# A change to a kernel

A Trainium2 kernel in Tile. Each change is traced through the code before it is run; then its result is given, and at the end why.

## The inputs

From the reference program:

~~~python
D_MODEL = 2048
BATCH = 1
SEQ = 256
DEPTH = 2
CHUNK = 64
Q_BLOCK = 128
D_MIX = D_MODEL
D_ATT = D_MIX // 2
D_SSM = D_MIX - D_ATT
N_HEADS = 8
HEAD_DV = D_ATT // N_HEADS
HEAD_DK = HEAD_DV // 2
SSM_GROUP = 16
N_GROUPS = D_SSM // SSM_GROUP
STATE = 64
N_BUCKETS = 32
MAX_DISTANCE = 128
EPS = 1e-6
NEG_INF = -1e30
D_IN = 4 * D_ATT + 2 * D_SSM
kernel_name = "hybrid_diffattn_s5_parallel_heads"
_drawn_inputs = setup_inputs
def setup_inputs(seed: int = 0) -> dict:
    key = jax.random.key(seed)
    ks = jax.random.split(key, 20)
    f32 = jnp.float32
    nrm = lambda k, shape, s: jax.random.normal(k, shape, f32) * s
    x = jax.random.normal(ks[0], (BATCH, SEQ, D_MODEL), f32)
    rel_bias = nrm(ks[1], (N_BUCKETS, N_HEADS), 0.1)
    pre_norm_g = 1.0 + nrm(ks[2], (DEPTH, D_MODEL), 0.02)
    post_norm_g = 1.0 + nrm(ks[3], (DEPTH, D_MODEL), 0.02)
    w_in = nrm(ks[4], (DEPTH, D_MODEL, D_IN), D_MODEL ** -0.5)
    lambda_q1 = nrm(ks[5], (DEPTH, HEAD_DK), 0.1)
    lambda_k1 = nrm(ks[6], (DEPTH, HEAD_DK), 0.1)
    lambda_q2 = nrm(ks[7], (DEPTH, HEAD_DK), 0.1)
    lambda_k2 = nrm(ks[8], (DEPTH, HEAD_DK), 0.1)
    subln_g = 1.0 + nrm(ks[9], (DEPTH, HEAD_DV), 0.02)
    ssm_a_re = -0.5 + nrm(ks[10], (DEPTH, N_GROUPS, STATE), 0.01)
    ssm_a_im = (math.pi * jnp.arange(STATE, dtype=f32))[None, None, :] + nrm(ks[11], (DEPTH, N_GROUPS, STATE), 0.01)
    ssm_log_dt = jax.random.uniform(ks[12], (DEPTH, N_GROUPS), f32, math.log(1e-3), math.log(1e-1))
    ssm_b_re = nrm(ks[13], (DEPTH, N_GROUPS, STATE, SSM_GROUP), (2 * SSM_GROUP) ** -0.5)
    ssm_b_im = nrm(ks[14], (DEPTH, N_GROUPS, STATE, SSM_GROUP), (2 * SSM_GROUP) ** -0.5)
    ssm_c_re = nrm(ks[15], (DEPTH, N_GROUPS, SSM_GROUP, STATE), (2 * STATE) ** -0.5)
    ssm_c_im = nrm(ks[16], (DEPTH, N_GROUPS, SSM_GROUP, STATE), (2 * STATE) ** -0.5)
    ssm_d = nrm(ks[17], (DEPTH, D_SSM), 1.0)
    w_glu = nrm(ks[18], (DEPTH, D_SSM, 2 * D_SSM), D_SSM ** -0.5)
    w_out = nrm(ks[19], (DEPTH, D_MIX, D_MODEL), D_MIX ** -0.5)
    return {"x": x, "rel_bias": rel_bias, "pre_norm_g": pre_norm_g, "post_norm_g": post_norm_g,
            "w_in": w_in, "lambda_q1": lambda_q1, "lambda_k1": lambda_k1,
            "lambda_q2": lambda_q2, "lambda_k2": lambda_k2, "subln_g": subln_g,
            "ssm_a_re": ssm_a_re, "ssm_a_im": ssm_a_im, "ssm_log_dt": ssm_log_dt,
            "ssm_b_re": ssm_b_re, "ssm_b_im": ssm_b_im, "ssm_c_re": ssm_c_re,
            "ssm_c_im": ssm_c_im, "ssm_d": ssm_d, "w_glu": w_glu, "w_out": w_out}
def setup_inputs(seed=0):
    import zlib
    import numpy as np
    out = dict(_drawn_inputs(seed))
    spreads = {}
    factors = {'subln_g': 2.802,
     'ssm_a_re': 8.0,
     'ssm_b_re': 3.039,
     'ssm_b_im': 3.097,
     'ssm_c_re': 3.063,
     'ssm_c_im': 3.01}
    for name, (base, spread) in spreads.items():
        noise = np.random.default_rng([zlib.crc32(name.encode()), seed]).standard_normal(out[name].shape)
        drawn = base * np.exp(spread * noise) if base else spread * noise
        out[name] = __import__('jax').numpy.asarray(drawn.astype(out[name].dtype))
    for name, factor in factors.items():
        out[name] = (out[name] * factor).astype(out[name].dtype)
    return out
~~~

## The kernel

This version passes the check below.

~~~python
import math
from collections import deque
from contextlib import ExitStack
import concourse.bass as bass
import concourse.tile as tile
from concourse import mybir
from concourse._compat import with_exitstack
from concourse.masks import make_identity
F32 = mybir.dt.float32
F32R = mybir.dt.float32r
I32 = mybir.dt.int32
AF = mybir.ActivationFunctionType
ALU = mybir.AluOpType
AX = mybir.AxisListType
DEPTH = 2
D = 2048
HEADS = 8
NPAIR = 32
EPS = 1e-6
NEG = -1e30
MAGIC = 12582912.0
SC = 70
Y0 = 81
YS = 3
GELU_C = math.sqrt(2.0 / math.pi)
BUCKET_STARTS = [0, 1, 2, 3, 4, 5, 6, 7, 8, 12, 16, 23, 32, 46, 64, 91]
COL = {"q": 0, "k": 1024, "v": 2048, "za": 3072, "u": 4096, "zs": 5120}
@with_exitstack
def hybrid_trunk(ctx: ExitStack, tc, x, rel_bias, pre_norm_g, post_norm_g, w_in, lambda_q1, lambda_k1,
                 lambda_q2, lambda_k2, subln_g, ssm_a_re, ssm_a_im, ssm_log_dt, ssm_b_re, ssm_b_im,
                 ssm_c_re, ssm_c_im, ssm_d, w_glu, w_out, onehot, out):
    nc = tc.nc
    V, A, P, G, SY = nc.vector, nc.scalar, nc.tensor, nc.gpsimd, nc.sync
    cp = ctx.enter_context(tc.tile_pool(name="cp", bufs=1))
    rp = ctx.enter_context(tc.tile_pool(name="rp", bufs=1))
    wp = ctx.enter_context(tc.tile_pool(name="wp", bufs=5))
    sp = ctx.enter_context(tc.tile_pool(name="sp", bufs=3))
    tp = ctx.enter_context(tc.tile_pool(name="tp", bufs=3))
    t5 = ctx.enter_context(tc.tile_pool(name="t5", bufs=2))
    ty = ctx.enter_context(tc.tile_pool(name="ty", bufs=1))
    scp = ctx.enter_context(tc.tile_pool(name="sc", bufs=1))
    st = ctx.enter_context(tc.tile_pool(name="st", bufs=2))
    pa = ctx.enter_context(tc.tile_pool(name="pa", bufs=4, space=bass.MemoryType.PSUM))
    pb = ctx.enter_context(tc.tile_pool(name="pb", bufs=4, space=bass.MemoryType.PSUM))
    dp = ctx.enter_context(tc.tile_pool(name="dp", bufs=1, space=bass.MemoryType.DRAM))
    def R(i, name, dt=F32):
        return rp.tile([128, 2048], dt, tag=f"r{i}", name=name)
    def side(name):
        return pb.tile([128, 512], F32, tag="side", name=name)
    def acc(name):
        return pa.tile([128, 512], F32, tag="acc", name=name)
    def tmp(name):
        return tp.tile([128, 256], F32, tag="tmp", name=name)
    def tmp5(name):
        return t5.tile([128, 512], F32, tag="tmp5", name=name)
    load = [0.0]
    pload = [0.0]
    def tpose(o, i, idn):
        P.transpose(o, i, idn)
        pload[0] += 0.85 * i.shape[0]
    def cost(o):
        n = 1
        for d in o.shape[1:]:
            n *= d
        load[0] += 68 + n / 0.96
        return 68 + n / 0.96
    def mm4(o, l, r, start, stop):
        n, m = r.shape[-1], l.shape[-1]
        pload[0] += max(4 * n, 512) / 2.4 / (128 // max(m, 32)) * (1.0 if m > 64 else 1.7)
        mm(o, l, r, start, stop)
    def mm(o, l, r, start, stop):
        P.matmul(o, lhsT=l, rhs=r, start=start, stop=stop, skip_group_check=True)
    def tt(o, a, b, op):
        V.tensor_tensor(o, a, b, op=op)
        return cost(o)
    def mul(o, a, b):
        return tt(o, a, b, ALU.mult)
    def stt(o, a, s, b, op0, op1):
        V.scalar_tensor_tensor(out=o, in0=a, scalar=s, in1=b, op0=op0, op1=op1)
        return cost(o)
    def ts(o, a, s1, s2, op0, op1=None):
        if op1 is None:
            V.tensor_scalar(o, a, s1, None, op0=op0)
        else:
            V.tensor_scalar(o, a, s1, s2, op0=op0, op1=op1)
        return cost(o)
    def act(o, i, f, **kw):
        A.activation(out=o, in_=i, func=f, **kw)
    ident = cp.tile([128, 128], F32, name="ident")
    ones = cp.tile([128, 128], F32, name="ones")
    eye16 = cp.tile([128, 16], F32, name="eye16")
    bias = cp.tile([128, HEADS, 256], F32, name="bias")
    prm = cp.tile([128, 50], F32, name="prm")
    apow = cp.tile([128, 2, 64, 4], F32, name="apow")
    a4s = cp.tile([128, 2, 64], F32, name="a4s")
    cf = cp.tile([128, 2, 64], F32, name="cf")
    nlam = cp.tile([128, 2], F32, name="nlam")
    rbc = cp.tile([128, 256], F32, name="rbc")
    rst = cp.tile([128, 2, 2], F32, name="rst")
    ssx = cp.tile([128, 2, 4], F32, name="ssx")
    sso = cp.tile([128, 2, 4], F32, name="sso")
    t0t = cp.tile([128, 8, 112], F32, name="t0t")
    t0 = cp.tile([128, 2, 4, 4, 32], F32, name="t0")
    tabs = dp.tile([128, 3072], F32, name="tabs")
    tab = dp.tile([8, 384], F32, name="tab")
    uds = dp.tile([128, 2048], F32, name="uds")
    xsave = dp.tile([256, D], F32, name="xsave")
    pre_g = [prm[:, 16 * l:16 * l + 16] for l in range(2)]
    dsk = [prm[:, 32 + 8 * l:40 + 8 * l] for l in range(2)]
    subg = [prm[:, 48 + l:49 + l] for l in range(2)]
    w_in_v = [w_in[l].rearrange("(k p) c -> p k c", p=128) for l in range(2)]
    w_glu_v = [w_glu[l].rearrange("(k p) c -> p k c", p=128) for l in range(2)]
    w_out_v = [w_out[l].rearrange("(k p) c -> p k c", p=128) for l in range(2)]
    chunks = []
    for l in range(DEPTH):
        chunks += [(l, "U4", n) for n in range(4)] + [(l, "u", b) for b in range(4, 8)]
        for seg in ("q", "k"):
            chunks += [(l, seg, b) for b in range(8)]
        for n in range(2):
            for seg in ("v", "za"):
                chunks += [(l, seg, 4 * n + j) for j in range(4)]
        for seg, n in (("zs", 8), ("glu", 8), ("out", 16)):
            chunks += [(l, seg, b) for b in range(n)]
    NCH = len(chunks)
    LAYER = NCH // DEPTH
    raw = {}
    split = {}
    def emit_dma(hs):
        if hs >= 2 * NCH:
            return
        l, seg, b = chunks[hs // 2]
        h = hs % 2
        t = wp.tile([128, 1024], F32, tag="raw", name="raw")
        raw[hs] = t
        if seg in ("u", "q", "k", "zs"):
            c0 = COL[seg] + 128 * b
            src = w_in_v[l][:, 8 * h:8 * h + 8, c0:c0 + 128]
        elif seg == "glu":
            c0 = 1024 * (1 - h) + 128 * b
            src = w_glu_v[l][:, :, c0:c0 + 128]
        elif seg == "U4":
            src = w_in_v[l][:, 4 * b + 2 * h:4 * b + 2 * h + 2, COL["u"]:COL["u"] + 512]
        elif seg == "out":
            k0, c0 = 4 * (b % 4) + 2 * h, 512 * (b // 4)
            src = w_out_v[l][:, k0:k0 + 2, c0:c0 + 512]
        else:
            k0, c0 = 4 * (b % 4) + 2 * h, COL[seg] + 512 * (b // 4)
            src = w_in_v[l][:, k0:k0 + 2, c0:c0 + 512]
        SY.dma_start(out=t.rearrange("p (k c) -> p k c", k=src.shape[1]), in_=src)
    weave = deque()
    def fill(budget):
        while budget > 0 and weave:
            try:
                budget -= next(weave[0])
            except StopIteration:
                weave.popleft()
    def emit_hi(hs):
        if hs >= 2 * NCH:
            return
        hi = sp.tile([128, 1024], F32R, tag="hi", name="hi")
        act(hi, raw[hs], AF.Copy)
        split[hs] = (hi, None)
    def emit_lo(hs, budget):
        if hs >= 2 * NCH:
            return
        src, hi = raw.pop(hs), split[hs][0]
        lo = sp.tile([128, 1024], F32R, tag="lo", name="lo")
        hf = hi.bitcast(F32)
        if weave and budget > 0:
            fill(budget / 3)
            for p in range(2):
                c = slice(512 * p, 512 * p + 512)
                tt(lo[:, c], src[:, c], hf[:, c], ALU.subtract)
                fill(budget / 3)
        else:
            tt(lo, src, hf, ALU.subtract)
        split[hs] = (hi, lo)
    def newton(o, v, n):
        y = st.tile([128, n], F32, tag=f"nwy{n}", name="nwy")
        h = st.tile([128, n], F32, tag=f"nwh{n}", name="nwh")
        ts(y.bitcast(I32), v.bitcast(I32), 1, None, ALU.logical_shift_right)
        ts(y.bitcast(I32), y.bitcast(I32), -1.0, float(0x5F3759DF), ALU.mult, ALU.add)
        for it in range(3):
            mul(h, y, y)
            mul(h, h, v)
            if it < 2:
                stt(y, h, -3.0, y, ALU.add, ALU.mult)
                ts(v, v, 0.25, None, ALU.mult)
            else:
                stt(o, h, -3.0, y, ALU.add, ALU.mult)
    S = {}
    gens = []
    starts = {}
    def at(hs, g):
        starts.setdefault(hs, []).append(g)
    def advance(todo):
        again = []
        for g in todo:
            try:
                if next(g) == "psum":
                    again.append(g)
            except StopIteration:
                gens.remove(g)
        return again
    def run_first(hs):
        gens.extend(starts.pop(hs, []))
        return advance(list(gens))
    def run_second(todo):
        while todo:
            todo = advance(todo)
    def until(key):
        while key not in S:
            yield
    def load_params():
        pt = R(7, "pt")
        A.dma_start(out=pt[0:32, 0:128], in_=pre_norm_g.rearrange("l (k p) -> (l k) p", p=128))
        A.dma_start(out=pt[32:48, 0:128], in_=ssm_d.rearrange("l (k p) -> (l k) p", p=128))
        A.dma_start(out=pt[48:50, 0:128], in_=subln_g)
        G.dma_start(out=pt[0:64, 128:256], in_=ssm_a_re.rearrange("l (m g) p -> (l m) (g p)", g=2))
        G.dma_start(out=pt[64:128, 128:256], in_=ssm_a_im.rearrange("l (m g) p -> (l m) (g p)", g=2))
        G.dma_start(out=pt[0:64, 256:258], in_=ssm_log_dt.rearrange("l (m g) -> (l m) g", g=2))
        bt = R(8, "bt0")
        G.dma_start(out=bt[0:32, 0:384], in_=onehot)
        G.dma_start(out=bt[0:32, 384:392], in_=rel_bias)
        for i, v in enumerate((lambda_q1, lambda_k1, lambda_q2, lambda_k2)):
            G.dma_start(out=bt[:, 512 + 128 * i:640 + 128 * i].rearrange("p (l d) -> p l d", l=2),
                        in_=v.unsqueeze(0).to_broadcast([128, 2, 64]))
        S["pt"], S["bt0"] = pt, bt
    def params_gen():
        pt, bt = S["pt"], S["bt0"]
        V.tensor_copy(pt[0:64, 384:512].rearrange("p (g q) -> p g q", g=2),
                      pt[0:64, 256:258].unsqueeze(2).to_broadcast([64, 2, 64]))
        V.tensor_reduce(out=eye16, in_=ident.rearrange("p (a c) -> p c a", a=8), axis=AX.X, op=ALU.add)
        yield
        yield "psum"
        ps = side("psp")
        tpose(ps[:, 0:128], pt[:, 128:256], ident)
        tpose(ps[:, 128:192], pt[0:64, 384:512], ident[0:64, 0:64])
        mm4(ps[0:8, 192:512], bt[0:32, 384:392], bt[0:32, 0:320], True, True)
        ps2 = side("psp2")
        mm4(ps2[0:8, 0:64], bt[0:32, 384:392], bt[0:32, 320:384], True, True)
        w = pt[:, 512:].rearrange("p (a c) -> p a c", c=64)
        names = {}
        def T(nm):
            names.setdefault(nm, len(names))
            return w[:, names[nm]]
        act(T("ar"), ps[:, 0:64], AF.Copy)
        act(T("ai"), ps[:, 64:128], AF.Copy)
        act(T("ld"), ps[:, 128:192], AF.Copy)
        act(bt[0:8, 1024:1344], ps[0:8, 192:512], AF.Copy)
        act(bt[0:8, 1344:1408], ps2[0:8, 0:64], AF.Copy)
        weave.append(params_ops(T, bt))
        SY.dma_start(out=tab, in_=bt[0:8, 1024:1408])
        yield
        SY.dma_start(out=tabs, in_=tab.rearrange("h r -> (h r)").unsqueeze(0).to_broadcast([128, 3072]))
        yield
        SY.dma_start(out=bias, in_=bass.AP(tensor=tabs.tensor, offset=tabs.offset + 127,
                                          ap=[[3071, 128], [384, 8], [1, 256]]))
        G.memset(bias[0:64, :, 192:256], NEG)
    def both(*gs):
        gs = list(gs)
        while gs:
            for g in list(gs):
                try:
                    yield next(g)
                except StopIteration:
                    gs.remove(g)
    def params_ops(T, bt):
        def exp_ops(o, xin):
            c, t, n, r, q = T("ec"), T("et"), T("en"), T("er"), T("eq")
            yield ts(c, xin, -87.0, 88.0, ALU.max, ALU.min)
            yield ts(t, c, 1.4426950408889634, MAGIC + 127.0, ALU.mult, ALU.add)
            yield ts(n, t, MAGIC + 127.0, None, ALU.subtract)
            yield stt(r, n, -0.693359375, c, ALU.mult, ALU.add)
            yield stt(r, n, 2.12194440e-4, r, ALU.mult, ALU.add)
            yield ts(q, r, 1.0 / 5040, 1.0 / 720, ALU.mult, ALU.add)
            yield mul(q, q, r)
            for k in (120.0, 24.0, 6.0, 2.0, 1.0):
                yield stt(q, q, 1.0 / k, r, ALU.add, ALU.mult)
            yield ts(t.bitcast(I32), t.bitcast(I32), 23, None, ALU.logical_shift_left)
            yield stt(o, q, 1.0, t, ALU.add, ALU.mult)
        yield from exp_ops(T("dt"), T("ld"))
        yield mul(T("xr"), T("dt"), T("ar"))
        yield mul(T("th"), T("dt"), T("ai"))
        def trig_ops():
            t, n, r, x2, s, c = T("tt"), T("tn"), T("tr"), T("x2"), T("sn"), T("cs")
            yield ts(t, T("th"), 1.0 / (2 * math.pi), MAGIC, ALU.mult, ALU.add)
            yield ts(n, t, MAGIC, None, ALU.subtract)
            yield stt(r, n, -6.28125, T("th"), ALU.mult, ALU.add)
            yield stt(r, n, -1.93500518798828125e-3, r, ALU.mult, ALU.add)
            yield stt(r, n, -3.01991598e-7, r, ALU.mult, ALU.add)
            yield ts(r, r, 0.5, None, ALU.mult)
            yield mul(x2, r, r)
            sc = [1.0 / 6227020800, -1.0 / 39916800, 1.0 / 362880, -1.0 / 5040, 1.0 / 120, -1.0 / 6]
            cc = [1.0 / 479001600, -1.0 / 3628800, 1.0 / 40320, -1.0 / 720, 1.0 / 24, -0.5]
            yield ts(s, x2, sc[0], sc[1], ALU.mult, ALU.add)
            yield ts(c, x2, cc[0], cc[1], ALU.mult, ALU.add)
            yield mul(s, s, x2)
            yield mul(c, c, x2)
            for k in range(2, 6):
                yield stt(s, s, sc[k], x2, ALU.add, ALU.mult)
                yield stt(c, c, cc[k], x2, ALU.add, ALU.mult)
            yield stt(s, s, 1.0, r, ALU.add, ALU.mult)
            yield ts(c, c, 1.0, None, ALU.add)
            yield stt(c, c, 2.0, s, ALU.mult, ALU.mult)
            yield mul(x2, s, s)
            yield ts(x2, x2, -2.0, 1.0, ALU.mult, ALU.add)
        yield from both(exp_ops(T("mag"), T("xr")), trig_ops())
        x2, c = T("x2"), T("cs")
        pr = [apow[:, 0, :, e] for e in range(4)]
        pi = [apow[:, 1, :, e] for e in range(4)]
        yield mul(pr[0], T("mag"), x2)
        yield mul(pi[0], T("mag"), c)
        def cf_ops():
            yield ts(T("nr"), pr[0], 1.0, None, ALU.subtract)
            yield mul(T("den"), T("ar"), T("ar"))
            yield mul(T("d2"), T("ai"), T("ai"))
            yield tt(T("den"), T("den"), T("d2"), ALU.add)
            V.reciprocal(out=T("den"), in_=T("den"))
            yield cost(T("den"))
            for o, p, q, op in ((0, T("nr"), pi[0], ALU.add), (1, pi[0], T("nr"), ALU.subtract)):
                yield mul(T("d2"), p, T("ar"))
                yield mul(T("d3"), q, T("ai"))
                yield tt(T("d2"), T("d2"), T("d3"), op)
                yield mul(cf[:, o], T("d2"), T("den"))
        def pow_ops():
            for e, s, o in ((1, 0, 0), (2, 1, 0), (3, 1, 1)):
                yield mul(T("p2"), pr[s], pr[o])
                yield mul(T("p3"), pi[s], pi[o])
                yield tt(pr[e], T("p2"), T("p3"), ALU.subtract)
                yield mul(T("p2"), pr[s], pi[o])
                yield mul(T("p3"), pi[s], pr[o])
                yield tt(pi[e], T("p2"), T("p3"), ALU.add)
        yield from both(cf_ops(), pow_ops())
        V.tensor_copy(a4s[:, 1], pi[3])
        yield ts(a4s[:, 0], pi[3], -1.0, None, ALU.mult)
        S["pw"] = True
        lm = bt[:, 1536:1792].rearrange("p (a b) -> p a b", a=2)
        for j in range(2):
            yield mul(lm[:, j], bt[:, 512 + 256 * j:640 + 256 * j], bt[:, 640 + 256 * j:768 + 256 * j])
        le = bt[:, 1792:1796]
        V.tensor_reduce(out=le, in_=bt[:, 1536:1792].rearrange("p (a d) -> p a d", d=64), axis=AX.X, op=ALU.add)
        yield 300
        act(le, le, AF.Exp)
        for l in range(2):
            lam_init = 0.8 - 0.6 * math.exp(-0.3 * l)
            yield stt(nlam[:, l:l + 1], le[:, 2 + l:3 + l], -lam_init, le[:, l:l + 1], ALU.add, ALU.subtract)
        S["params"] = True
    def prep_gen(l, slots, w_first):
        K = f"{l}"
        cslot, wslots, gslots = slots
        bt = R(2, "bt")
        cn = R(cslot, "cn")
        cm = R(4, "cm")
        G.memset(cm, 0.0)
        bv = bt[:, 0:1024].rearrange("p (a m c) -> p a m c", a=2, m=NPAIR)
        for a, src in enumerate((ssm_b_re, ssm_b_im)):
            SY.dma_start(out=bv[:, a], in_=src[l].rearrange("(m g) p c -> (g p) m c", g=2))
        cd = cn.rearrange("p (a b d q) -> p a b d q", a=2, b=8, d=2)
        for a, src in enumerate((ssm_c_re, ssm_c_im)):
            for d in range(2):
                SY.dma_start(out=cd[:, a, :, d], in_=src[l].rearrange("(b g) c p -> (g c) b p", g=8))
        for _ in range(4):
            yield
        cv = cn.rearrange("p (a b q) -> p a b q", a=2, b=8)
        cmv = cm.rearrange("p (m a q) -> p m a q", m=NPAIR, a=2)
        ccv = bt[:, 1024:2048].rearrange("p (a m c) -> p a m c", a=2, m=NPAIR)
        for a in range(2):
            for hb in range(2):
                yield "psum"
                ps = side("psc")
                for j in range(4):
                    tpose(ps[:, 128 * j:128 * j + 128], cv[:, a, 4 * hb + j], ident)
                yield
                psv = ps.rearrange("p (m g c) -> p m g c", g=2, c=16)
                for d in range(2):
                    rows = slice(64 * d, 64 * d + 64)
                    act(cmv[rows, 16 * hb:16 * hb + 16, a, 16 * d:16 * d + 16], psv[rows, :, d], AF.Copy,
                        scale=1.0 if a == 0 else -1.0)
                    act(ccv[rows, a, 16 * hb:16 * hb + 16], psv[rows, :, d], AF.Copy)
        yield from until("pw")
        while l and not S["zfree"]:
            yield
        if l == 0:
            zb = rp.tile([128, 4096], F32, tag="big", name="zb")
            zt = [zb[:, 0:2048], zb[:, 2048:4096]]
        else:
            zt = [R(5, "z0"), R(6, "z1")]
        tcn = R(cslot, "ztmp")
        weave.append(z_ops(l, bv, zt, tcn))
        if not w_first:
            weave.append(g_ops(l, ccv, tcn, gslots))
        yield from until("z" + K)
        yield "psum"
        ps = side("pst")
        zv = [z.rearrange("p (a m q) -> p a m q", a=2, m=16) for z in zt]
        for b in range(8):
            for a in range(2):
                for q in range(4):
                    m = 4 * b + q
                    mm4(ps[32 * q:32 * q + 32, 64 * b:64 * b + 64], cmv[:, m, a], zv[m // 16][:, a, m % 16],
                       a == 0, a == 1)
        yield
        act(t0t[:, :, 0:64], ps.rearrange("p (b q) -> p b q", b=8), AF.Copy)
        yield
        dd = tcn[:, 896:1024].rearrange("p (b c) -> p b c", b=8)
        mul(dd, eye16.unsqueeze(1).to_broadcast([128, 8, 16]), dsk[l].unsqueeze(2).to_broadcast([128, 8, 16]))
        tt(t0t[:, :, 48:64], t0t[:, :, 48:64], dd, ALU.add)
        S["cmfree" + K] = True
        if not w_first:
            yield from until("g" + K)
        wi = []
        while l and not S["wfree"]:
            yield
        for b in range(8):
            if b % 4 == 0:
                wi.append(R(wslots[b // 4], "wi"))
            yield "psum"
            ps = side("psw")
            for pp in range(2):
                m = 4 * b + 2 * pp
                for a in range(2):
                    tpose(ps[:, 128 * (2 * pp + a):128 * (2 * pp + a) + 128],
                          zt[m // 16][:, 1024 * a + 64 * (m % 16):1024 * a + 64 * (m % 16) + 128], ident)
            yield
            psv = ps.rearrange("p (h a g q) -> p h a g q", h=2, a=2, g=2)
            wv = wi[b // 4].rearrange("p (b h r a q) -> p b h r a q", b=4, h=2, r=2, a=2)[:, b % 4]
            for r in range(2):
                for g in range(2):
                    act(wv[64 * g:64 * g + 64, :, r], psv[64 * r:64 * r + 64, :, :, g], AF.Copy)
        S["wi" + K] = [w.rearrange("p (b i q) -> p b i q", b=4, i=8) for w in wi]
        if w_first:
            weave.append(g_ops(l, ccv, tcn, gslots))
        yield
    def z_ops(l, bv, zt, tcn):
        cfl = [cf[:, a, 32 * l:32 * l + 32] for a in range(2)]
        apl = [apow[:, a, 32 * l:32 * l + 32, :] for a in range(2)]
        for hf in range(2):
            zv = zt[hf].rearrange("p (a m e c) -> p a m e c", a=2, m=16, e=4)
            zl = zv[:, :, :, 3]
            ms = slice(16 * hf, 16 * hf + 16)
            br, bi = bv[:, 0, ms], bv[:, 1, ms]
            cr = cfl[0][:, ms].unsqueeze(2).to_broadcast([128, 16, 16])
            ci = cfl[1][:, ms].unsqueeze(2).to_broadcast([128, 16, 16])
            t = tcn[:, 0:256].rearrange("p (m c) -> p m c", c=16)
            yield mul(zl[:, 0], br, cr)
            yield mul(t, bi, ci)
            yield tt(zl[:, 0], zl[:, 0], t, ALU.subtract)
            yield mul(zl[:, 1], bi, cr)
            yield mul(t, br, ci)
            yield tt(zl[:, 1], zl[:, 1], t, ALU.add)
            z0 = [zl[:, a].unsqueeze(2).to_broadcast([128, 16, 3, 16]) for a in range(2)]
            ap = [apl[a][:, ms, 0:3][:, :, ::-1].unsqueeze(3).to_broadcast([128, 16, 3, 16]) for a in range(2)]
            t = tcn[:, 0:768].rearrange("p (m e c) -> p m e c", e=3, c=16)
            yield mul(zv[:, 0, :, 0:3], z0[0], ap[0])
            yield mul(t, z0[1], ap[1])
            yield tt(zv[:, 0, :, 0:3], zv[:, 0, :, 0:3], t, ALU.subtract)
            yield mul(zv[:, 1, :, 0:3], z0[1], ap[0])
            yield mul(t, z0[0], ap[1])
            yield tt(zv[:, 1, :, 0:3], zv[:, 1, :, 0:3], t, ALU.add)
        S[f"z{l}"] = True
    def g_ops(l, ccv, tcn, gslots):
        while f"cmfree{l}" not in S:
            yield 100
        apl = [apow[:, a, 32 * l:32 * l + 32, :] for a in range(2)]
        gs = []
        for hf in range(2):
            gc = R(gslots[hf], "gc")
            gv = gc.rearrange("p (m a e c) -> p m a e c", m=16, a=2, e=4)
            ms = slice(16 * hf, 16 * hf + 16)
            cc = [ccv[:, a, ms].unsqueeze(2).to_broadcast([128, 16, 4, 16]) for a in range(2)]
            ap = [apl[a][:, ms].unsqueeze(3).to_broadcast([128, 16, 4, 16]) for a in range(2)]
            tg = tcn[:, 1024:2048].rearrange("p (m e c) -> p m e c", e=4, c=16)
            yield mul(gv[:, :, 0], cc[0], ap[0])
            yield mul(tg, cc[1], ap[1])
            yield tt(gv[:, :, 0], gv[:, :, 0], tg, ALU.subtract)
            yield mul(gv[:, :, 1], cc[0], ap[1])
            yield mul(tg, cc[1], ap[0])
            yield stt(gv[:, :, 1], gv[:, :, 1], -1.0, tg, ALU.mult, ALU.subtract)
            gs.append(gc)
        S[f"gc{l}"] = gs
        S[f"g{l}"] = True
    def build(l, n):
        xt = S["xt"]
        for j in range(2):
            ps = side("psx")
            for i in range(2):
                k = 4 * n + 2 * j + i
                for t in range(2):
                    tpose(ps[:, 256 * i + 128 * t:256 * i + 128 * t + 128],
                                xt[t][:, 128 * k:128 * k + 128], ident)
            for i in range(2):
                k = 4 * n + 2 * j + i
                pv = ps[:, 256 * i:256 * i + 256]
                act(S["hthi"][:, k], pv, AF.Copy, scale=pre_g[l][:, k:k + 1])
                stt(S["htlo"][:, k], pv, pre_g[l][:, k:k + 1], S["hthi"].bitcast(F32)[:, k], ALU.mult, ALU.subtract)
    def rstd_gen(l):
        xt = S["xt"]
        for n in range(4):
            for t in range(2):
                j = tmp5("junk")
                act(j, xt[t][:, 512 * n:512 * n + 512], AF.Square, accum_out=ssx[:, t, n:n + 1])
            yield
        v = st.tile([128, 2], F32, tag="nv", name="nv")
        V.tensor_reduce(out=v, in_=ssx, axis=AX.X, op=ALU.add)
        ts(v, v, 1.0 / D, EPS, ALU.mult, ALU.add)
        newton(rst[:, 0], v, 2)
        ts(rst[:, 1], rst[:, 0], -0.0625, None, ALU.mult)
        ts(rst[:, 0], rst[:, 0], -0.125, None, ALU.mult)
        dg = tmp("dg")
        for t in range(2):
            ts(dg[:, 128 * t:128 * t + 128], ident, rst[:, 0, t:t + 1], None, ALU.mult)
        yield
        yield "psum"
        ps = side("psr")
        mm4(ps[:, 0:256], ones, dg, True, True)
        act(rbc, ps[:, 0:256], AF.Copy)
        yield
    def u_store(b0):
        cut = lambda t: t.rearrange("p (m b c) -> p m (b c)", m=4, b=8)[:, :, 64 * b0:64 * b0 + 256]
        SY.dma_start(out=cut(uds), in_=cut(S["u"]))
    def u_load(b0):
        src = uds.rearrange("(q g n) (m r) -> g m n q r", q=4, g=2, m=4)
        dst = S["U"].rearrange("p (q b) c -> p q (b c)", q=4)
        c = slice(64 * b0, 64 * b0 + 256)
        for g in range(2):
            for m in range(4):
                r = 64 * g + 16 * m
                SY.dma_start(out=dst[r:r + 16, :, c], in_=src[g, m, :, :, c])
    def s_gen(l):
        yield from until(f"wi{l}")
        H = rp.tile([128, 2, NPAIR, 64], F32, tag="big", name="H")
        S["H"] = H
        G.memset(H[:, :, :, 0:1], 0.0)
        U = S["U"]
        for b in range(8):
            while b >= 4 and not S["u2"]:
                yield
            yield "psum"
            ps = side("pss")
            wi = S[f"wi{l}"][b // 4]
            for q in range(4):
                for a in range(2):
                    for g in range(2):
                        rows = slice(64 * g, 64 * g + 64)
                        c = 256 * a + 64 * q
                        mm4(ps[rows, c:c + 64], wi[rows, b % 4, 2 * q + a], U[rows, 8 * q + b], True, True)
            yield
            psv = ps.rearrange("p (a q c) -> p a q c", a=2, q=4)
            act(H[:, :, 4 * b:4 * b + 4, 1:64], psv[:, :, :, 0:63], AF.Copy)
        yield
        weave.append(scan_ops(l))
    def scan_ops(l):
        H = S["H"]
        ar = apow[:, 0, 32 * l:32 * l + 32, 3].unsqueeze(1).to_broadcast([128, 2, 32])
        ai = a4s[:, :, 32 * l:32 * l + 32]
        for s in range(2, 64):
            t1 = scp.tile([128, 2, 32], F32, tag="sc1", name="sc1")
            t2 = scp.tile([128, 2, 32], F32, tag="sc2", name="sc2")
            yield mul(t1, H[:, :, :, s - 1], ar) + SC
            yield mul(t2, H[:, ::-1, :, s - 1], ai)
            yield tt(t1, t1, H[:, :, :, s], ALU.add) + SC
            yield tt(H[:, :, :, s], t1, t2, ALU.add) + SC
        S[f"h{l}"] = True
    def y_gen(l, j):
        assert f"h{l}" in S
        if j == 0:
            S["G"] = R(0, "gm")
            G.memset(S["G"], 0.0)
        H, U, gm = S["H"], S["U"], S["G"]
        for k in range(2):
            b = 2 * j + k
            gc = S[f"gc{l}"][b // 4].rearrange("p (m c) -> p m c", c=16)[:, 32 * (b % 4):32 * (b % 4) + 32]
            gmv = gm[:, 1024 * k:1024 * k + 1024].rearrange("p (m c) -> p m c", c=32)
            for g in range(2):
                rows = slice(64 * g, 64 * g + 64)
                act(gmv[rows, :, 16 * g:16 * g + 16], gc[rows], AF.Copy)
        yield "psum"
        yield "psum"
        pw = []
        for k in range(2):
            pw.append(side("psu"))
            for i in range(4):
                tpose(pw[k][0:64, 128 * i:128 * i + 128], t0t[:, 2 * j + k, 48 - 16 * i:112 - 16 * i], ident)
        yield
        for k in range(2):
            psv = pw[k].rearrange("p (i q g c) -> p i q g c", i=4, g=2, c=16)
            tv = t0[:, k].rearrange("p q i c -> p i q c")
            for g in range(2):
                act(tv[64 * g:64 * g + 64, :, :, 16 * g:16 * g + 16], psv[0:64, :, :, g], AF.Copy)
        yield "psum"
        py = side("psy")
        for q in range(4):
            for a in range(3):
                for k in range(2):
                    b = 2 * j + k
                    po = py[64 * k:64 * k + 64, 128 * q:128 * q + 128]
                    if a < 2:
                        c = 1024 * k + 256 * q + 128 * a
                        mm4(po, H[:, a, 4 * b + q], gm[:, c:c + 128], a == 0, False)
                    else:
                        mm4(po, U[:, 8 * q + b], t0[:, k, q].rearrange("p i c -> p (i c)"), False, True)
        yield
        yt = ty.tile([128, 1024], F32, tag="y", name="y")
        y, sq = yt[:, 0:512], yt[:, 512:1024]
        pv = py.rearrange("p (q i c) -> p i q c", q=4, i=4)
        cut = lambda t: t.rearrange("p (i q c) -> p i q c", q=4, i=4)
        act(cut(y), pv, AF.Copy)
        act(cut(sq), pv, AF.Square, scale=math.sqrt(0.044715))
        stt(sq, sq, 1.0, y, ALU.add, ALU.mult)
        yield
        act(sq, sq, AF.Tanh, scale=GELU_C)
        stt(y, sq, 1.0, y, ALU.add, ALU.mult)
        if j == 0:
            S["ghi"], S["glo"] = R(5, "ghi", F32R), R(6, "glo", F32R)
        yield
        yield "psum"
        pg = side("psg")
        for i in range(4):
            tpose(pg[:, 128 * i:128 * i + 128], y[:, 128 * i:128 * i + 128], ident)
        yield
        hv = S["ghi"].rearrange("p (b c i) -> p i b c", b=8, i=4)[:, :, 2 * j:2 * j + 2]
        lv = S["glo"].rearrange("p (b c i) -> p i b c", b=8, i=4)[:, :, 2 * j:2 * j + 2]
        yv = pg.rearrange("p (i b c) -> p i b c", i=4, b=2)
        act(hv, yv, AF.Copy)
        tt(lv, yv, hv.bitcast(F32), ALU.subtract)
        S[f"y{l}{j}"] = True
    BLK = (slice(256, 384), slice(0, 256))
    def soft_gen(l, h):
        q, k = S["q"], S["k"]
        if h == 0:
            S["att"] = R(2, "att")
            S["as"] = st.tile([128, 2, 16], F32, tag="as", name="as")
        w_ = S["att"][:, 384 * (h % 4):384 * (h % 4) + 384]
        e_ = S["att"][:, 1536:1920]
        s1 = S["as"]
        yield "psum"
        lg = [side("lga"), side("lgb")]
        for o, t in ((0, 1), (256, 0)):
            n = 128 * t + 128
            for m in range(2):
                rows = slice(64 * m, 64 * m + 64)
                mm4(lg[m][:, o:o + n], q[rows, 256 * h + 128 * t:256 * h + 128 * t + 128], k[rows, 256 * h:256 * h + n], True, True)
        yield
        mx = st.tile([128, 4], F32, tag="mx", name="mx")
        sm = st.tile([128, 4], F32, tag="sm", name="sm")
        for m, p in enumerate((w_, e_)):
            for b, bb in enumerate((slice(128, 256), slice(0, 256))):
                V.tensor_tensor_reduce(out=p[:, BLK[b]], in0=lg[m][:, BLK[b]], in1=bias[:, h, bb], op0=ALU.add,
                                       op1=ALU.max, scale=1.0, scalar=-3e38, accum_out=mx[:, 2 * m + b:2 * m + b + 1])
                cost(p[:, BLK[b]])
        ts(mx, mx, -1.0, None, ALU.mult)
        for m, p in enumerate((w_, e_)):
            for b in range(2):
                j = 2 * m + b
                act(p[:, BLK[b]], p[:, BLK[b]], AF.Exp, bias=mx[:, j:j + 1], accum_out=sm[:, j:j + 1])
        yield
        rc = st.tile([128, 4], F32, tag="rc", name="rc")
        V.reciprocal(out=rc, in_=sm)
        V.tensor_copy(s1[:, 0, 2 * h:2 * h + 2], rc[:, 0:2])
        cc = st.tile([128, 2], F32, tag="cc", name="cc")
        stt(cc, sm[:, 0:2], nlam[:, l:l + 1], rc[:, 2:4], ALU.mult, ALU.mult)
        for b in range(2):
            stt(w_[:, BLK[b]], e_[:, BLK[b]], cc[:, b:b + 1], w_[:, BLK[b]], ALU.mult, ALU.add)
    def pv_gen(l, h):
        v, za, s1 = S["v"], S["za"], S["as"]
        w_ = S["att"][:, 384 * (h % 4):384 * (h % 4) + 384]
        yield "psum"
        ps = side("pwt")
        for j in range(3):
            tpose(ps[:, 128 * j:128 * j + 128], w_[:, 128 * j:128 * j + 128], ident)
        yield
        wt = scp.tile([128, 384], F32, tag="wt", name="wt")
        act(wt, ps[:, 0:384], AF.Copy)
        yield "psum"
        po = side("po")
        vv = v.rearrange("p (t c) -> p t c", t=2)[:, :, 128 * h:128 * h + 128]
        mm4(po[:, 0:128], wt[:, 256:384], vv[:, 0], True, True)
        mm4(po[:, 128:256], wt[:, 0:128], vv[:, 0], True, False)
        mm4(po[:, 128:256], wt[:, 128:256], vv[:, 1], False, True)
        yield
        for b in range(2):
            j = tmp("junk")
            act(j[:, 0:128], po[:, 128 * b:128 * b + 128], AF.Square, accum_out=s1[:, 1, 2 * h + b:2 * h + b + 1])
        zv = za.rearrange("p (t c) -> p t c", t=2)[:, :, 128 * h:128 * h + 128]
        mul(zv, zv, po[:, 0:256].rearrange("p (t c) -> p t c", t=2))
        S[f"att{l}{h}"] = True
        if h % 4 == 3:
            w = slice(2 * (h - 3), 2 * (h - 3) + 8)
            a = st.tile([128, 8], F32, tag="a8", name="a8")
            sc = st.tile([128, 8], F32, tag=f"scal{h // 4}", name="scal")
            yield
            mul(a, s1[:, 1, w], s1[:, 0, w])
            stt(a, a, 1.0 / 128, s1[:, 0, w], ALU.mult, ALU.mult)
            ts(a, a, EPS, None, ALU.add)
            newton(sc, a, 8)
            yield
            lam_init = 0.8 - 0.6 * math.exp(-0.3 * l)
            stt(sc, sc, -0.125 * (1.0 - lam_init), s1[:, 0, w], ALU.mult, ALU.mult)
            mul(sc.rearrange("p (h t) -> p h t", t=2), sc.rearrange("p (h t) -> p h t", t=2),
                rst[:, 1].unsqueeze(1).to_broadcast([128, 4, 2]))
            S[f"scal{l}{h // 4}"] = sc
    def attfin_gen(l, h):
        yield from until(f"scal{l}{h // 4}")
        sc = S[f"scal{l}{h // 4}"]
        za = S["za"]
        for t in range(2):
            c = slice(1024 * t + 128 * h, 1024 * t + 128 * h + 128)
            act(za[:, c], za[:, c], AF.Copy, scale=sc[:, 2 * (h % 4) + t:2 * (h % 4) + t + 1])
        yield
        yield "psum"
        ps = side("psf")
        for t in range(2):
            tpose(ps[:, 128 * t:128 * t + 128], za[:, 1024 * t + 128 * h:1024 * t + 128 * h + 128], ident)
        yield
        act(S["mxhi"][:, h], ps[:, 0:256], AF.Copy, scale=subg[l])
        stt(S["mxlo"][:, h], ps[:, 0:256], subg[l], S["mxhi"].bitcast(F32)[:, h], ALU.mult, ALU.subtract)
        yield
    def evac(l, seg, b, ac):
        if seg in ("U4", "u"):
            for j, a in enumerate(ac):
                bb = j if seg == "U4" else b
                o = S["u"].rearrange("p (m b c) -> p b c m", m=4, b=8)[:, bb]
                mul(o, a[:, 0:256].rearrange("p (c m) -> p c m", m=4),
                    rbc.rearrange("p (c m) -> p c m", m=4))
        elif seg in ("q", "k"):
            stt(S[seg][:, 256 * b:256 * b + 256], ac[0][:, 0:256], 0.125 if seg == "q" else 1.0, rbc, ALU.mult, ALU.mult)
        elif seg == "v":
            for t in range(2):
                c0 = 1024 * t + 512 * (b // 4)
                act(S["v"][:, c0:c0 + 512], ac[t], AF.Copy, scale=rst[:, 0, t:t + 1])
        elif seg == "za":
            th = []
            for t in range(2):
                th.append(tmp5("th"))
                act(th[t], ac[t], AF.Tanh, scale=rst[:, 1, t:t + 1])
            yield
            for t in range(2):
                c0 = 1024 * t + 512 * (b // 4)
                stt(S["za"][:, c0:c0 + 512], th[t], 1.0, ac[t], ALU.add, ALU.mult)
        elif seg == "zs":
            z = tmp("z")
            th = tmp("thz")
            mul(z, ac[0][:, 0:256], rbc)
            act(th, z, AF.Tanh, scale=0.5)
            yield
            stt(S["zs"][:, 256 * b:256 * b + 256], th, 1.0, z, ALU.add, ALU.mult)
        elif seg == "glu":
            th = tmp("thg")
            act(th, ac[0][:, 0:256], AF.Tanh, scale=0.25)
            yield
            stt(th, th, 1.0, S["zs"][:, 256 * b:256 * b + 256], ALU.add, ALU.mult)
            stt(th, ac[0][:, 256:512], 0.125, th, ALU.mult, ALU.mult)
            act(S["mxhi"][:, 8 + b], th, AF.Copy)
            yield
            tt(S["mxlo"][:, 8 + b], th, S["mxhi"].bitcast(F32)[:, 8 + b], ALU.subtract)
        elif seg == "out":
            n = b // 4
            for t in range(2):
                j = tmp5("junk")
                act(j, ac[t], AF.Square, accum_out=sso[:, t, n:n + 1])
                stt(S["mg"][:, t, 512 * n:512 * n + 512], ac[t], -0.125, S["pg"][:, 512 * n:512 * n + 512], ALU.mult, ALU.mult)
        yield
    def main(hs):
        i, h = divmod(hs, 2)
        l, seg, b = chunks[i]
        hi, lo = split[hs]
        if seg == "U4":
            if i % LAYER == 0 and h == 0:
                S["acc"] = [acc(f"ac{j}") for j in range(4)]
            hv = hi.rearrange("p (k c) -> p k c", k=2)
            lv = lo.rearrange("p (k c) -> p k c", k=2)
            def one(kk, j):
                k = 4 * b + 2 * h + kk
                o = S["acc"][j][:, 0:256]
                c = slice(128 * j, 128 * j + 128)
                mm(o, hv[:, kk, c], S["hthi"][:, k], k == 0, False)
                mm(o, hv[:, kk, c], S["htlo"][:, k], False, False)
                mm(o, lv[:, kk, c], S["hthi"][:, k], False, k == 15)
            if b == 3 and h == 1:
                for j in range(4):
                    for kk in range(2):
                        one(kk, j)
            else:
                for kk in range(2):
                    for j in range(4):
                        one(kk, j)
            done = b == 3 and h == 1
        elif seg in ("u", "q", "k", "zs"):
            if h == 0:
                S["acc"] = [acc("ac")]
            o = S["acc"][0][:, 0:256]
            hv = hi.rearrange("p (k c) -> p k c", k=8)
            lv = lo.rearrange("p (k c) -> p k c", k=8)
            for kk in range(8):
                k = 8 * h + kk
                mm(o, hv[:, kk], S["hthi"][:, k], k == 0, False)
                mm(o, hv[:, kk], S["htlo"][:, k], False, False)
                mm(o, lv[:, kk], S["hthi"][:, k], False, k == 15)
            done = h == 1
        elif seg == "glu":
            if h == 0:
                S["acc"] = [acc("acg")]
            o = S["acc"][0][:, 256 * h:256 * h + 256]
            hv = hi.rearrange("p (k c) -> p k c", k=8)
            lv = lo.rearrange("p (k c) -> p k c", k=8)
            gh = S["ghi"].rearrange("p (b c) -> p b c", b=8)
            gl = S["glo"].rearrange("p (b c) -> p b c", b=8)
            for k in range(8):
                mm(o, hv[:, k], gh[:, k], k == 0, False)
                mm(o, hv[:, k], gl[:, k], False, False)
                mm(o, lv[:, k], gh[:, k], False, k == 7)
            done = h == 1
        else:
            if b % 4 == 0 and h == 0:
                S["acc"] = [acc("ac0"), acc("ac1")]
            hv = hi.rearrange("p (k c) -> p k c", k=2)
            lv = lo.rearrange("p (k c) -> p k c", k=2)
            ah, al = (S["mxhi"], S["mxlo"]) if seg == "out" else (S["hthi"], S["htlo"])
            for kk in range(2):
                k = 4 * (b % 4) + 2 * h + kk
                for t in range(2):
                    o = S["acc"][t]
                    c = slice(128 * t, 128 * t + 128)
                    mm(o, ah[:, k, c], hv[:, kk], k == 0, False)
                    mm(o, ah[:, k, c], lv[:, kk], False, False)
                    mm(o, al[:, k, c], hv[:, kk], False, k == 15)
            done = b % 4 == 3 and h == 1
        if done:
            S["done"] = evac(l, seg, b, S["acc"])
    def finish_layer(l, n):
        xt, mg = S["xt"], S["mg"]
        if n == 0:
            v = st.tile([128, 2], F32, tag="nv", name="nv")
            S["rs2"] = st.tile([128, 2], F32, tag="rs2", name="rs2")
            V.tensor_reduce(out=v, in_=sso, axis=AX.X, op=ALU.add)
            ts(v, v, 1.0 / D, EPS, ALU.mult, ALU.add)
            newton(S["rs2"], v, 2)
        c = slice(512 * n, 512 * n + 512)
        for t in range(2):
            stt(xt[t][:, c], mg[:, t, c], S["rs2"][:, t:t + 1], xt[t][:, c], ALU.mult, ALU.add)
            dst = out[0] if l == DEPTH - 1 else xsave
            SY.dma_start(out=dst[128 * t:128 * t + 128, c], in_=xt[t][:, c])
    def hooks(l, s):
        if s == 1 + l:
            at(cur[0], rstd_gen(l))
        if s == 8:
            S["u"] = R(0, "u")
        if s == 17:
            S["q"] = R(5, "q")
            S["k"] = R(6, "k")
        if s == 48:
            S["v"] = R(7, "v")
            S["za"] = R(1, "za")
        if s == 81:
            S["zs"] = R((3, 8)[l], "zs")
        if s == 96:
            S["mxhi"] = rp.tile([128, 16, 256], F32R, tag="hthi", name="mxhi")
            S["mxlo"] = rp.tile([128, 16, 256], F32R, tag="htlo", name="mxlo")
        if s == 104:
            S["pg"] = R(7, "pg")
            SY.dma_start(out=S["pg"], in_=post_norm_g[l].unsqueeze(0).to_broadcast([128, D]))
        if s == 112:
            S["mg"] = rp.tile([128, 2, D], F32, tag="big", name="mg")
        if s == 96 and l + 1 < DEPTH:
            at(cur[0], prep_gen(l + 1, (8, (8, 2), (4, 3)), False))
        if s == 124:
            S["xt"] = [R(0, "xt0"), R(1, "xt1")]
            for t in range(2):
                src = x[0] if l == 0 else xsave
                SY.dma_start(out=S["xt"][t], in_=src[128 * t:128 * t + 128])
        if s in (9, 17):
            u_store(0 if s == 9 else 4)
        if s in (10, 18):
            u_load(0 if s == 10 else 4)
        if s == 15:
            at(cur[0], s_gen(l))
        S["u2"] = s >= 20
        S["zfree"] = s >= 113
        S["wfree"] = l > 0
        for h in range(8):
            if s == (52 + 2 * h if h < 4 else 65 + 2 * (h - 4)):
                at(cur[0], soft_gen(l, h))
            if s == (63 + h if h < 4 else 79 + h - 4):
                at(cur[0], pv_gen(l, h))
        for j in range(4):
            if s == Y0 + YS * j:
                at(cur[0], y_gen(l, j))
        for h in range(8):
            if s == 96 + h:
                at(cur[0], attfin_gen(l, h))
    def warm(n):
        w = acc("warm")
        for _ in range(n):
            mm(w[:, 0:128], ones, ones, True, True)
    cur = [0]
    BUD = 2380.0
    with tc.manual_schedule():
        V.memset(ones, 1.0)
        make_identity(nc, ident)
        S["xt"] = [R(0, "xt0"), R(1, "xt1")]
        def load_x(n):
            for t in range(2):
                SY.dma_start(out=S["xt"][t][:, 512 * n:512 * n + 512], in_=x[0, 128 * t:128 * t + 128, 512 * n:512 * n + 512])
        load_params()
        load_x(0)
        emit_dma(0)
        emit_dma(1)
        load_x(1)
        emit_dma(2)
        emit_dma(3)
        load_x(2)
        emit_dma(4)
        load_x(3)
        G.memset(t0t, 0.0)
        G.memset(t0, 0.0)
        S["U"] = cp.tile([128, NPAIR, 64], F32, name="U")
        warm(8)
        ps = side("psg")
        P.transpose(ps[:, 0:50], S["pt"][0:50, 0:128], ident[0:50, 0:50])
        act(prm, ps[:, 0:50], AF.Copy)
        at(0, params_gen())
        at(2, prep_gen(0, (3, (1, 7), (4, 8)), True))
        S["done"] = None
        bal = 0.0
        for hs in range(2 * NCH):
            cur[0] = hs
            i, h = divmod(hs, 2)
            l, s = divmod(hs, 2 * LAYER)
            load[0] = pload[0] = 0.0
            if s == 0:
                if S["done"] is not None:
                    for _ in S["done"]:
                        pass
                    S["done"] = None
                S["hthi"] = rp.tile([128, 16, 256], F32R, tag="hthi", name="hthi")
                S["htlo"] = rp.tile([128, 16, 256], F32R, tag="htlo", name="htlo")
                if l:
                    warm(8)
                    emit_hi(hs + 2)
                    finish_layer(l - 1, 0)
                build(l, 0)
                if l:
                    finish_layer(l - 1, 1)
                if hs == 0:
                    for j in range(2):
                        emit_hi(j)
                        emit_lo(j, 0)
                    emit_dma(5)
            emit_dma(hs + 6)
            if S["done"] is not None:
                gens.insert(0, S["done"])
                S["done"] = None
            hooks(l, s)
            if hs + 2 not in split:
                emit_hi(hs + 2)
            if l and s in (1, 3):
                finish_layer(l - 1, (s + 3) // 2)
            todo = run_first(hs)
            bal = min(bal, 1500.0) + BUD + pload[0] - load[0] - 1130
            load[0] = 0.0
            emit_lo(hs + 2, 0 if s >= 140 or s < 5 else bal)
            bal -= max(0.0, load[0] - 1130)
            main(hs)
            pload[0] = 0.0
            run_second(todo)
            bal += pload[0]
            if s in (0, 2, 4):
                build(l, s // 2 + 1)
        for _ in S["done"]:
            pass
        for n in range(4):
            finish_layer(DEPTH - 1, n)
        assert not gens and not weave and not starts, (gens, weave, starts)
_INS = ["x", "rel_bias", "pre_norm_g", "post_norm_g", "w_in", "lambda_q1", "lambda_k1", "lambda_q2", "lambda_k2",
        "subln_g", "ssm_a_re", "ssm_a_im", "ssm_log_dt", "ssm_b_re", "ssm_b_im", "ssm_c_re", "ssm_c_im", "ssm_d",
        "w_glu", "w_out"]
_OUTS = [((1, 256, 2048), "float32")]
def _onehot(np):
    o = np.zeros((32, 384), np.float32)
    for r in range(383):
        rel = r - 255
        n = abs(rel)
        b = max(i for i, s in enumerate(BUCKET_STARTS) if s <= n)
        o[b + (16 if rel > 0 else 0), r] = 1.0
    return o
def kernel(**inputs):
    import numpy as _np
    import concourse.bacc as _bacc
    import concourse.tile as _tile
    from concourse import mybir as _mybir
    from concourse.bass_utils import run_bass_kernel_spmd as _run
    nc = _bacc.Bacc("TRN2", target_bir_lowering=False, num_devices=1)
    arrays, args = {}, []
    for name in _INS:
        a = _np.ascontiguousarray(inputs[name])
        arrays[f"in_{name}_dram"] = a
        args.append(nc.dram_tensor(f"in_{name}_dram", a.shape, _mybir.dt.from_np(a.dtype), kind="ExternalInput").ap())
    a = _onehot(_np)
    arrays["in_onehot_dram"] = a
    args.append(nc.dram_tensor("in_onehot_dram", a.shape, _mybir.dt.from_np(a.dtype), kind="ExternalInput").ap())
    for i, (shape, dtype) in enumerate(_OUTS):
        dt = _mybir.dt.from_np(_np.dtype(dtype))
        args.append(nc.dram_tensor(f"out_{i}_dram", shape, dt, kind="ExternalOutput").ap())
    with _tile.TileContext(nc) as tc:
        hybrid_trunk(tc, *args)
    r = _run(nc, [arrays], core_ids=[0])
    return r.results[0]["out_0_dram"]
~~~

## The check

Each version is built for the chip and then run in the instruction-level simulator with its race detector on. The run must end, and the outputs must be finite and agree with the reference within bounds. A version can fail by a data race, a semaphore race, a deadlock, NaN or inf, wrong values, a read of memory that it has not written, or a refusal by the build. The simulator fills memory that was never written with NaN and refuses most reads of bytes that still belong to an earlier tile. Tile gives a tile its slot at its first write; tiles of one tag take their slots in the order in which the code first writes them, while other ready work may be reordered; a deadlock over slots is found when the kernel is built. The race detector takes semaphore waits and drains, with what follows from them, as order. Queue order serves between TensorE's matmuls and transposes, except in the row-tile case below; on another engine it does not order a compute instruction's write after an earlier compute instruction's read, whatever the distance. It also counts as data races, when nothing orders them, two engines on one PSUM bank and 32-partition quadrant, reads included; two matmuls from different row tiles of one tiling mode into one bank and quadrant; and two Pool instructions in which different Q7 cores both read or both write the same 16 partitions, the cores being counted from each operand's start partition. A wait on an engine's compute instruction covers its earlier compute instructions. Most reads of SBUF or PSUM bytes last written under another tensor's name are refused, padding included.

## Change 1, to the kernel above

~~~diff
--- before.py
+++ after.py
@@ -21,7 +21,7 @@
 MAGIC = 12582912.0
 SC = 70
 Y0 = 81
-YS = 3
+YS = 4
 GELU_C = math.sqrt(2.0 / math.pi)
 BUCKET_STARTS = [0, 1, 2, 3, 4, 5, 6, 7, 8, 12, 16, 23, 32, 46, 64, 91]
 COL = {"q": 0, "k": 1024, "v": 2048, "za": 3072, "u": 4096, "zs": 5120}
~~~

### Trace

1. The diff has one hunk: the constant `YS` goes from 3 to 4. It is used only in `hooks`, in `if s == Y0 + YS * j: at(cur[0], y_gen(l, j))`. It touches no shape, tag or operand. It moves the start steps of `y_gen`, and so the writes to `G` (r0), `t0`, the `side` PSUM tiles, `y`, `ghi` (r5) and `glo` (r6).

2. Start steps. Before: 81, 84, 87, 90. After: 81, 85, 89, 93 for j = 0, 1, 2, 3. j = 0 is unmoved, so `assert f"h{l}" in S` meets the same state for it, and later starts can only find the key set.

3. Step numbers of the chunks. Per layer: U4 4, u 4, q 8, k 8, v and za 16, giving 40 chunks. Then zs takes chunks 40 to 47 (s 80 to 95), glu takes 48 to 55 (s 96 to 111), and out takes 56 to 71 (s 112 to 143). `LAYER` = 72. The first glu `main` is at s = 96.

4. How many steps does one `y_gen` take? `run_first` calls `next` once per generator. Those that give "psum" go into `todo`, which `run_second` advances until a plain yield. `run_second` comes after `main(hs)`. With start T:
   - T: gm copies, two "psum" yields, transposes into `psu`, plain yield.
   - T+1: copies into `t0`, "psum", matmuls into `psy`, plain yield.
   - T+2: `y`, `sq` and the first stt, plain yield.
   - T+3: tanh, stt, for j = 0 `S["ghi"], S["glo"] = R(5, ...), R(6, ...)`, plain yield.
   - T+4: "psum", transposes into `psg`, plain yield.
   - T+5: `act(hv, yv, AF.Copy)` and `tt(lv, yv, ...)` in `run_first`, then the end.

5. Finishing steps. Before: 86, 89, 92, 95, so the last falls one step ahead of 96. After: 86, 90, 94, 98.

6. Overlap of generators on `G`, `t0` and `y`. j = 1 starts at 85, when j = 0 is at T+4 and past its reads of `G` and `t0`. The others are four steps apart as well. The spacing is wider than before, so these shared tiles are used in a looser order. That suspicion closes.

7. Which columns does j = 3 write? `hv = S["ghi"].rearrange("p (b c i) -> p i b c", b=8, i=4)[:, :, 2*j:2*j+2]` takes b = 6 and 7. With 2048 columns over 8 b, each b is 256 columns, so j = 3 writes columns 1536 to 2047, and the same in `glo`. j = 0, 1, 2 write columns 0 to 1535.

8. Which columns does glu read at s = 96? `main` has `gh = S["ghi"].rearrange("p (b c) -> p b c", b=8)` and `for k in range(8)` with `mm(o, hv[:, k], gh[:, k], ...)`, `gl[:, k]`, and `gh[:, k]` again. k = 6 and 7 name columns 1536 to 2047. All eight k are read in the one half step. Could `run_first(96)` have written them already? At 96 the j = 3 generator is at T+3: tanh and stt only. Its `psg` transposes come in `run_second(97)`, and its writes in `run_first(98)`, after `main(96)` and `main(97)`.

9. Does Tile's dependency tracking put the write first? It orders accesses as the code issues them. A later write in code is held behind the earlier read as WAR, so the reads at 96 and 97 precede the write at 98.

10. What lies in those bytes in layer 0? Tag r5 last held `q` (from s = 17) and r6 held `k`, both filled over 2048 columns by `evac`. `ghi` and `glo` take the slots with j = 0's first write at s = 86, under new names. Columns 1536 to 2047 have no write under `ghi` or `glo` yet, and the contents belong to the earlier tiles `q` and `k`. Such a read is refused, before any output values exist.

11. Other places, briefly. `gm` in r0 is last read by j = 3 at s = 94, and r0 is renamed at 124. The second `gc` in r8 is read by j = 3 at 93, and `prep_gen(1)` first takes r8 at 96. `psu` uses two of four `side` slots at 93 and is drained at 94; `psy` and `psg` are each drained on the next step or the one after. No circular wait appears. `cmfree` and `zfree` do not depend on `YS`.

12. Weighing: the riskiest access is the glu matmul read of `gh[:, 6]`, `gh[:, 7]` and their `glo` partners at s = 96. It is met on every schedule in layer 0, since the writer comes two steps later in code. Wrong values would follow only if the read were tolerated. The forecast is a read of bytes never written under `ghi` or `glo`, still holding `q` and `k`.

Verdict before the run: it reads memory that it has not written, or goes out of bounds (chance of passing: 2 in 100).

### Result

The version read memory that it had not written, or went out of bounds.

~~~text
RuntimeError: Attempt to read data for sbuf tensor ghi_3833 (id: 514) accessed memory that's potentially conflicting with
  - q_1008 (line 47, id: 108)
~~~

## Trying a fix

Steps 8 and 10 found this: `ghi_3833` is the `ghi` whose columns 1536 to 2047 glu reads at 96, and `q_1008` is r5's earlier tile. Starts must end by 91 and stay three apart; moving `Y0` forward would endanger the `h` assert.

~~~diff
--- before.py
+++ after.py
@@ -885,5 +885,5 @@
                 at(cur[0], pv_gen(l, h))
         for j in range(4):
-            if s == Y0 + YS * j:
+            if s == min(Y0 + YS * j, 91 - 3 * (3 - j)):
                 at(cur[0], y_gen(l, j))
         for h in range(8):
~~~

Starts become 81, 85, 88 and 91: `YS` of 4 holds wherever it fits. The last generator writes `ghi` and `glo` in `run_first(96)`, ahead of `main(96)`. Gaps of three passed before, so the single `y` tile is still read at T+4 before its next write. The first start keeps its `h` assert. The remaining risk is a new alignment of `side` tiles or of `prep_gen(1)` at 96, whose r8 write follows the `gc` reads at 91. Chance of passing: 93 in 100.

The patched version passed the check.

The pass confirms that the last `ghi` and `glo` writes at 96, issued in `run_first(96)` before `main(96)`, suffice in both layers; the patched version was not run on a chip. It cures the fault by issuing the last writes ahead of the first read in the code, so that the read gets a dependency on them. It gives up the gap of four for j = 2 and 3, and leaves no spare step before glu. Whether `Y0 = 79`, which would keep all gaps at four, meets the `h` assert was not tried.

## Why change 1 failed

The deciding rule comes from the stated check: most reads of bytes that still belong to an earlier tile are refused, this matmul read among them. A read issued before the write gets no dependency on it. Before the change j = 3 wrote its blocks at 95, one step ahead of the first read. A chip would be harmed, by the code's own order: the matmuls would take old `q` and `k` values as activations and give wrong sums (not run).

The trace in hindsight. Step 8 decided it, with the write columns of step 7 and the name check of step 10. Blocks 0 to 5 are written by 94, so only 6 and 7 are missing at 96. The failing run settles that the read is refused under the name `ghi`, against `q`. Step 11's remarks on `gm`, `gc` and the `side` slots hold in the code. The run reached the simulator, so the build found no deadlock over slots; it does not test the rest of them. The patched version passed with different starts, 81, 85, 88 and 91, so it does not test a gap of four throughout either. No second fault showed.

To carry over. When a change delays the start of a staged generator, add the number of steps from its start to its last write to the last start and compare the resulting write step with the first consumer that reads any of the bytes it writes, and where the two fall in one step, their order in the code, since a read issued before the write gets no dependency on it.
